# A change to a kernel

A Trainium2 kernel in raw Bass. Each change is traced through the code before it is run; then its result is given, and at the end why.

## The inputs

From the reference program:

~~~python
D_MODEL = 1024
BATCH = 1
SEQ = 256
DEPTH = 2
GRID_W = 64
CTX_LEN = 256
EPS = 1e-6
ROPE_BASE = 10000.0
ATTN_BLOCK = 128
A_HEADS = 4
A_DK = 128
A_DV = 128
A_WIDTH = A_HEADS * A_DK
HGRN_CHUNK = 16
B_HEADS = 4
B_HALF = 64
B_DV = 2 * B_HALF
B_WIDTH = B_HEADS * B_DV
EVEN_IN = 5 * A_WIDTH + 3 * B_WIDTH
C_HEADS = 16
C_KV_HEADS = 4
C_HEAD_DIM = 64
C_WINDOW = 128
ODD_IN = (C_HEADS + 2 * C_KV_HEADS) * C_HEAD_DIM
N_EXPERTS = 16
N_GROUPS = 4
EXPERTS_PER_GROUP = N_EXPERTS // N_GROUPS
TOP_K = 2
D_EXPERT = 1024
MOE_BLOCK = 128
N_EVEN = (DEPTH + 1) // 2
N_ODD = DEPTH // 2
F32 = jnp.float32
DEPTH_2 = 1
F_GROUP_W = 128
F_WIDTH = D_MODEL // 2
F_GROUPS = F_WIDTH // F_GROUP_W
D_INNER = (3 * D_MODEL) // 2
SSD_HEAD_DIM = 64
SSD_HEADS = D_INNER // SSD_HEAD_DIM
SSD_GROUPS = 4
D_STATE = 128
CONV_W = 3
CHUNK = 128
CONV_CH = D_INNER + 2 * SSD_GROUPS * D_STATE
N_BRANCH = 2
P_IN = F_WIDTH + D_INNER + CONV_CH + 2 * SSD_HEADS + N_BRANCH * D_MODEL
EC_FACTOR = 2
def setup_inputs(seed=0):
    out = dict(first_inputs(seed))
    for name, value in second_inputs(seed + 1).items():
        if name != "x":
            out[name + "_2"] = value
    return out
def setup_inputs(seed=0):
    import zlib
    import numpy as np
    out = dict(_drawn_inputs(seed))
    spreads = {}
    factors = {'hgrn_lb_logits': 3.872,
     'hgrn_onorm_g': 3.215,
     'swa_sink': 8.0,
     'norm_ffn_post_2': 4.029,
     'd_skip_2': 2.953}
    for name, (base, spread) in spreads.items():
        noise = np.random.default_rng([zlib.crc32(name.encode()), seed]).standard_normal(out[name].shape)
        drawn = base * np.exp(spread * noise) if base else spread * noise
        out[name] = __import__('jax').numpy.asarray(drawn.astype(out[name].dtype))
    for name, factor in factors.items():
        out[name] = (out[name] * factor).astype(out[name].dtype)
    return out
~~~

## The kernel

This version passes the check below. Parts that the changes do not touch are left out, as marked.

~~~python
import math
import numpy as np
import concourse.bass as bass
from concourse import mybir
P = 128
D = 1024
NS = 5
SLOT = 8 * 512
F32 = mybir.dt.float32
U32 = mybir.dt.uint32
I32 = mybir.dt.int32
F32R = mybir.dt.float32r
# ... lines 13 to 18 left out
C_ID, C_LE, C_LT, C_GE, C_COS, C_SIN, C_ROT, C_NF, C_NB = 0, 128, 256, 384, 512, 768, 1024, 1152, 1280
# ... lines 20 to 76 left out
        self.sem, self.base, self.step = sem, base, step
    def __call__(self, n):
        return self.sem, self.base + self.step * (n + 1)
class Signals:
    def __init__(self, nc):
        self.nc, self.idle, self.made = nc, {}, 0
    def new(self, name, by, step=1):
        idle = self.idle.setdefault(by, [])
        if idle:
            sem, base = idle.pop(0)
        else:
            self.made += 1
            sem, base = self.nc.alloc_semaphore(f"{name}_{self.made}"), 0
        sig = Sig(sem, base, step)
        sig.by = by
        return sig
    def retire(self, total, *sigs):
        for s in sigs:
            self.idle[s.by].append((s.sem, s.base + s.step * total))
class Steps:
    def __init__(self, eng, sem):
        self.eng, self.sem, self.n = eng, sem, 0
    def add(self, ins):
        ins.then_inc(self.sem, 1)
        self.n += 1
# ... lines 102 to 111 left out
    def add(self, key, src, by, k=8, width=512):
        self.at[key] = len(self.rows)
        self.rows.append((src, by, k, width))
        self.order.append(self.count[by])
        self.count[by] += 1
# ... lines 117 to 135 left out
def program(nc, I, out):
    pe, dve, act, pool, sp = nc.tensor, nc.vector, nc.scalar, nc.gpsimd, nc.sync
    S = Signals(nc)
# ... lines 139 to 152 left out
    def tile(name, words, at, dt=F32, parts=P):
        placed[0] += 1
        return nc.alloc_sbuf_tensor_at(f"{name}_{placed[0]}", [parts, words], dt, offset=low + 4 * at)[:, :]
# ... lines 156 to 162 left out
    X = fixed("X", 4 * D).rearrange("p (c d) -> p c d", c=4)
    MOD = fixed("MOD", D, parts=12)
    KC = fixed("KC", C_KEEP + 7)[:, 0:C_KEEP]
# ... lines 166 to 176 left out
    ident = KC[:, C_ID:C_ID + P]
    PS = nc.alloc_psum_tensor("PS", [P, 4096], F32)[:, :]
    def bank(i, n=1):
        return PS[:, i * 512:(i + n) * 512]
    def room(name, words, at, dt=F32, parts=P):
        assert at + words <= ROOM, (name, at + words)
        return tile(name, words, A0 + at, dt, parts)
    def chunked(a, c):
        return a.rearrange("p (c n) -> p c n", c=c)
# ... lines 186 to 199 left out
    def mm(o, l, r, start, stop, **kw):
        return pe.matmul(o, l, r, start=start, stop=stop, **kw)
    W = Pieces()
    def cols(w, n, k0=0, k=8, width=512):
        return w[k0:k0 + k * P, n:n + width].rearrange("(c p) n -> p c n", p=P)
    ada, win, wo = I["ada_w"], I["even_w_in"][0], I["even_w_out"][0]
    moe = {"g": I["moe_w_gate"], "u": I["moe_w_up"], "d": I["moe_w_down"]}
    def add_ada(tag, w, js):
        for h in range(2):
            for j in js:
                W.add((tag, j, h), cols(w, 1024 * j + 512 * h), "pe")
    PAIRS = (("g", 0), ("g", 1), ("u", 0), ("u", 1), ("d", 0), ("d", 1))
    add_ada("ada0", ada[0], range(2))
    for n in range(4):
        W.add(("in", n), cols(win, 512 * n), "dve")
    add_ada("ada0", ada[0], range(2, 6))
    add_ada("ada1", ada[1], range(6))
    for n in range(4, 8):
        W.add(("in", n), cols(win, 512 * n), "dve")
    for n in range(2):
        W.add(("wo", n), cols(wo, 512 * n), "dve")
    def add_half_rows(key, w):
        for h in range(2):
            W.add(key + (h,), cols(w, 0, k0=512 * h, k=4, width=D), "dve", k=4, width=D)
# ... lines 224 to 230 left out
    for n in range(3):
        W.add(("qkv", n), cols(I["odd_w_qkv"][0], 512 * n), "pe")
    add_ada("ada2", I["w_mod_2"][0], range(6))
    for n in range(2):
        W.add(("owo", n), cols(I["odd_w_out"][0], 512 * n), "pe")
    moe1 = len(W.rows)
    for e in range(16):
        for m, h in PAIRS:
            W.add((1, e, m, h), cols(moe[m][1, e], 0, k0=512 * h, k=4, width=D), "pe", k=4, width=D)
    end1 = len(W.rows)
    w2 = I["w_in_2"][0]
    W.add(("dt", 0), cols(w2, 4608, width=48), "pe", width=48)
    for n in (4, 0, 1, 2, 3):
        W.add(("xbc", n), cols(w2, 2048 + 512 * n), "pe" if n == 4 else "dve")
    for n in range(3):
        W.add(("z", n), cols(w2, 512 + 512 * n), "dve")
    W.add(("uf", 0), cols(w2, 0), "dve")
    for h in range(2):
        W.add(("sso", 0, h), cols(I["w_ssd_out_2"][0], 512 * h), "dve")
        W.add(("sso", 1, h), cols(I["w_ssd_out_2"][0], 512 * h, k0=1024, k=4), "dve", k=4)
    for h in range(2):
        W.add(("four", h), cols(I["w_fourier_2"][0], 512 * h, k=4), "pe", k=4)
    for n in (0, 2, 1, 3):
        W.add(("gate", n), cols(w2, 4656 + 512 * n), "dve")
    for h in range(2):
        W.add(("wout", h), cols(I["w_out_2"][0], 512 * h), "dve")
    moe2 = len(W.rows)
# ... lines 258 to 267 stand in the diff
    W.place(range(3), end1, moe2)
    W.place((), moe2, end2, extra=(3, 4, 8, 11, 9), once=(9,), first=moe2 + 3, going=moe2 - 3)
    landed_sems = [nc.alloc_semaphore(f"piece_landed_{n}") for n in range(12)]
    used = S.new("piece_used", "pe")
    cut_high = S.new("cut_high", "act")
    cut_low = S.new("cut_low", "dve")
    unit_done = S.new("unit_done", "pe")
    wide_slots = {}
    def piece(key):
        n = W.at[key]
        s, (_, _, k, width) = W.slot[n], W.rows[n]
        a = ring_t[:, s * SLOT:(s + 1) * SLOT] if s < NS else wide_slots[s]
        return chunked(a[:, 0:k * width], k), n
# ... lines 281 to 287 left out
    def consumed(n):
        return used(W.order[n])
# ... lines 290 to 297 left out
    def half_rows(m, mt):
        return [((0, m, mt, h), q) for h in range(2) for q in range(4)]
# ... lines 300 to 307 left out
    def sync_pieces(start, end):
        for n in range(start, end):
            src, by, k, width = W.rows[n]
# ... lines 311 to 315 left out
            dst, _ = piece(next_key[n])
            sp.dma_start(dst, src).then_inc(landed(n)[0], 16)
    next_key = {n: key for key, n in W.at.items()}
    class Cut:
        def __init__(self, first, n, bufs, source=None, sigs=None):
            self.first, self.n, self.bufs = first, n, bufs
            self.source = source
            self.high, self.low, self.done = sigs or (cut_high, cut_low, unit_done)
        def weights(self, i):
            if self.source:
                return self.source(i)
            return piece_unit(*units[self.first + i])
        def through(self, i):
            return self.done(self.first + i)
        def scalar(self, i):
# ... lines 331 to 334 left out
            if i >= len(self.bufs):
                act.wait_ge(*self.done(self.first + i - len(self.bufs)))
            act.copy(self.bufs[i % len(self.bufs)][0], w).then_inc(self.high.sem, 1)
        def vector(self, i):
            if i >= self.n:
                return
            w, _ = self.weights(i)
            high, low = self.bufs[i % len(self.bufs)]
            dve.wait_ge(*self.high(self.first + i))
            dve.tensor_tensor(low, w, high.bitcast(F32), ALU.subtract).then_inc(self.low.sem, 1)
        def tensor_T(self, i, outs, parts, q):
            h, l = (two(a) for a in self.bufs[i % len(self.bufs)])
            xh, xl = parts
            pe.wait_ge(*self.low(self.first + i))
            for j, o in enumerate(outs):
# ... lines 350 to 356 left out
        def tensor(self, i, outs, parts, q, first, last):
            h, l = (two(a) for a in self.bufs[i % len(self.bufs)])
            pe.wait_ge(*self.low(self.first + i))
            for o, (th, tl) in zip(outs, parts):
                for c in range(2):
                    s_, e_ = first and c == 0, last and c == 1
# ... lines 363 to 366 left out
        def tensor_row(self, i, outs, parts, k):
            h, l = (two(a) for a in self.bufs[i % len(self.bufs)])
            xh, xl = (a[:, k, :] for a in parts)
            pe.wait_ge(*self.low(self.first + i))
            for j, o in enumerate(outs):
                mm(o, xh, h[:, j, :], k == 0, False)
                mm(o, xh, l[:, j, :], False, False)
            for j, o in enumerate(outs):
# ... lines 375 to 380 left out
    def normed(chunks, shift, scale, U, HT, rs, squares, there=(), mod_there=()):
# ... lines 382 to 396 left out
        class stage:
            def scalar():
                if squares is not None:
                    for s in there:
                        act.wait_ge(*s)
                    for i, c in enumerate(chunks):
                        if i:
                            act.wait_ge(*squared(i - 1))
                        act.activation(squares, X[:, c, :], ACT.Square, accum_out=rs[:, i:i + 1]).then_inc(squared.sem, 1)
# ... lines 406 to 408 left out
                for i in range(1, n, 2):
                    act.mul(U[:, chunks[i], :], X[:, chunks[i], :], rs[:, i:i + 1]).then_inc(odd_made.sem, 1)
# ... lines 411 to 426 left out
            def vector_rows():
# ... lines 428 to 430 left out
                for i in range(0, n, 2):
                    dve.tensor_scalar(U[:, chunks[i], :], X[:, chunks[i], :], rs[:, i:i + 1], None, ALU.mult).then_inc(even_made.sem, 1)
# ... lines 433 to 485 left out
    MODS = []
    for tag, half, bias, gains, dst, js in (
            ("ada0", 0, I["ada_b"][0], ((2, I["norm_mix_g"][0]), (8, I["norm_ffn_g"][0])), None, range(2)),
            ("ada0", 0, I["ada_b"][0], ((2, I["norm_mix_g"][0]), (8, I["norm_ffn_g"][0])), M0, range(2, 6)),
            ("ada1", 0, I["ada_b"][1], ((2, I["norm_mix_g"][1]), (8, I["norm_ffn_g"][1])), M1, range(6)),
            ("ada2", 1, I["b_mod_2"][0], ((2, I["norm_mix_pre_2"][0]), (4, I["norm_mix_post_2"][0]),
                                          (8, I["norm_ffn_pre_2"][0]), (10, I["norm_ffn_post_2"][0])), M2, range(6))):
# ... lines 493 to 507 left out
    def mod_gpsimd(u):
        _, _, bias, gains, _, _, h = MODS[u]
        _, GB, br = mod_tiles(u)
# ... lines 511 to 519 left out
        for row, g in gains:
            for r in range(2):
                pool.dma_start(GB[row + r:row + r + 1, :], to_row(g)[:, sl]).then_inc(loaded.sem, 16)
    def mod_tensor(u):
        tag, half, _, _, _, js, h = MODS[u]
        sums, _, br = mod_tiles(u)
        groups, whole = mod_banks(u)
        for j in js:
# ... lines 528 to 535 left out
            last.then_inc(used.sem, 1)
# ... lines 537 to 547 left out
    def mod_vector(u):
        tag, _, _, _, dst, js, h = MODS[u]
        sums, GB, _ = mod_tiles(u)
        for _ in js:
# ... lines 552 to 559 left out
    def mod_scalar(u):
        _, _, _, _, dst, js, h = MODS[u]
        _, GB, _ = mod_tiles(u)
        for _ in js:
            yield
        act.wait_ge(*mod_done(u))
        act.dma_start(dst[:, 512 * h:512 * h + 512], GB).then_inc(mod_out.sem, 16)
        yield
    def all_of(g):
        for _ in g:
# ... lines 570 to 582 left out
    def front_sync():
# ... lines 584 to 587 left out
        sp.dma_start(X[:, 0:2, :], I["x"][0].rearrange("(c p) d -> p c d", p=P)).then_inc(x_in.sem, 16)
        sp.dma_start(X[:, 2:4, :], I["ctx"][0].rearrange("(c p) d -> p c d", p=P)).then_inc(x_in.sem, 16)
        sync_pieces(0, end0)
    def front_tensor():
        pe.wait_ge(*c_in(3))
        pe.wait_ge(*consts_in(0))
        pe.transpose(bank(7)[:, 0:32], c_rows, ident[0:32, 0:32]).then_inc(c_turned.sem, 1)
# ... lines 595 to 636 left out
    Q, FF, FB = (fm(room(n, 2048, 2048 * i)) for i, n in enumerate(("Q", "FF", "FB")))
# ... lines 638 to 661 left out
    def part_scalar(HT, HP, q):
        sl = slice(2 * q, 2 * q + 2)
        act.copy(HP[0][:, sl, :], HT[:, sl, :]).then_inc(part_high.sem, 1)
# ... lines 665 to 668 left out
    def project_a_scalar():
# ... lines 670 to 677 left out
        for n in range(3):
# ... lines 679 to 683 left out
            for h in range(4):
                dst = (Q, FF, FB)[n][:, :, h, :]
# ... lines 686 to 694 left out
    def project_a_vector():
# ... lines 696 to 721 left out
        for n in range(3):
# ... lines 723 to 726 left out
            if n == 0:
                vs.settle(dve.tensor_tensor(t8, lg[:, 0:8], lg[:, 8:16], ALU.max))
                vs.settle(dve.tensor_tensor(t8, t8, lg[:, 16:24], ALU.max))
                dve.tensor_tensor(l3, l3, t8.unsqueeze(1).to_broadcast([P, 3, 8]), ALU.subtract).then_inc(lb_taken.sem, 1)
# ... lines 731 to 746 left out
    def project_a_tensor():
# ... lines 748 to 750 left out
        pe.transpose(bank(7)[:, 0:24], lbr[0:24, :], ident[0:24, 0:24]).then_inc(lb_turned.sem, 1)
# ... lines 752 to 795 left out
    def level_tiles(d, step, l):
        e2, _, ee, kk, qq, _, _, _ = hgrn_tiles[d]
# ... lines 798 to 800 left out
    def hgrn_vector(d):
        _, lt, _, _, _, A_, tA, Sf = hgrn_tiles[d]
# ... lines 803 to 827 left out
        for step, c in enumerate(chunk_order(d)):
# ... lines 829 to 831 left out
            for i in range(10):
# ... lines 833 to 836 left out
                if i < 7:
# ... lines 838 to 845 left out
                    e, _ = level_tiles(d, step, l)
# ... lines 847 to 890 left out
    def hgrn_scalar(d):
        _, lt, _, _, _, A_, tA, Sf = hgrn_tiles[d]
# ... lines 893 to 906 left out
        for step, c in enumerate(chunk_order(d)):
            _, cum = keys_and_sums(d, c)
# ... lines 909 to 939 left out
            act.copy(tA, hgrn_bank(d, 10 * step + 7)).then_inc(R["t_taken"].sem, 1)
            yield
    def hgrn_tensor(d):
        _, lt, _, _, _, A_, tA, Sf = hgrn_tiles[d]
# ... lines 944 to 951 left out
        for step, c in enumerate(chunk_order(d)):
            Qf = Q[:, c, :, :].rearrange("p h t -> p (h t)")
            kt_, _ = keys_and_sums(d, c)
# ... lines 955 to 1040 left out
    G = chunked(room("G", 2048, 0), 4)
# ... lines 1042 to 1047 left out
    def onorm_scalar():
        act.dma_start(HT.rearrange("p c t -> p (c t)"), HD).then_inc(ht_in.sem, 16)
        act.dma_start(X[:, 0:2, :], I["x"][0].rearrange("(c p) d -> p c d", p=P)).then_inc(x_back.sem, 16)
        act.dma_start(X[:, 2:4, :], I["ctx"][0].rearrange("(c p) d -> p c d", p=P)).then_inc(x_back.sem, 16)
# ... lines 1052 to 1072 left out
    def onorm_gpsimd():
        after_meeting(pool, 2)
        pool.wait_ge(*mod_out(3))
        pool.dma_start(MOD[4:12, :], M0[4:12, :]).then_inc(mod_back.sem, 16)
# ... lines 1077 to 1100 left out
    NZ = XROWS // P
    def project_b_gpsimd():
# ... lines 1103 to 1107 left out
        for dst, n in [(XP, n) for n in range(NZ)] + [(YP, n) for n in range(16, NZ)]:
            pool.dma_start(dst[n * P:(n + 1) * P, :].rearrange("p (a b) -> p a b", a=4),
                           zeros.unsqueeze(1).to_broadcast([P, 4, 256])).then_inc(xp_zero.sem, 16)
    def project_b_scalar():
        for q in range(4):
            act.copy(HP2[0][:, 2 * q:2 * q + 2, :], HT[:, 2 * q:2 * q + 2, :]).then_inc(part_high.sem, 1)
# ... lines 1114 to 1130 left out
    def project_b_vector():
        def rope(dst, i, b):
# ... lines 1133 to 1135 left out
            dve.tensor_tensor(dst, dst, rope_t, ALU.add).then_inc(roped.sem, 1)
# ... lines 1137 to 1142 left out
        for n in range(4):
            for q in range(4):
                cutB.vector(4 * n + q + 2)
            if n == 0:
# ... lines 1147 to 1154 left out
                dve.tensor_reduce(l2, two(lt), AX.X, ALU.add).then_inc(lam_summed.sem, 1)
# ... lines 1156 to 1175 left out
    def project_b_tensor():
        def rope(src, i, b):
            pe.wait_ge(*raw(i))
            mm(b[:, 0:256], KC[:, C_ROT:C_ROT + P], src, True, True).then_inc(rope_made.sem, 1)
# ... lines 1180 to 1206 left out
    YC = chunked(room("YC", 2048, 2048), 4)
# ... lines 1208 to 1215 left out
    even_taken, odd_taken, y_taken = S.new("even_taken", "dve"), S.new("odd_taken", "act"), S.new("y_taken", "dve")
# ... lines 1217 to 1227 left out
    def diff_tensor():
        def scores(u):
            qi, h = divmod(u, 4)
            k0, nk = keys_of(qi)
# ... lines 1232 to 1237 left out
        def turn(u):
# ... lines 1239 to 1241 left out
            if u > 1:
                pe.wait_ge(*(even_taken, odd_taken)[u % 2](u // 2 - 1))
# ... lines 1244 to 1246 left out
        def values(u):
            qi, h = divmod(u, 4)
            k0, nk = keys_of(qi)
            pe.wait_ge(*(even_taken, odd_taken)[u % 2](u // 2))
# ... lines 1251 to 1276 left out
    def diff_vector():
# ... lines 1278 to 1299 left out
        def keep(u):
            if u % 4 == 3:
                dve.wait_ge(*valued(u))
                first = inv[:, 2 * u - 6:2 * u + 2].rearrange("p (h m) -> p h m", m=2)[:, :, 0:1]
# ... lines 1304 to 1336 left out
    gate_spread, gate_taken = S.new("gate_spread", "pe"), S.new("gate_taken", "dve")
# ... lines 1338 to 1340 left out
    def wo_tensor():
        for t in range(8):
            c, src = t // 2, (G, YC)[t % 2]
# ... lines 1344 to 1407 left out
    def routed(layer, chunks, BL, zeroed, resume):
# ... lines 1409 to 1429 left out
        chance, row_turned, row_made = S.new("chances", "act"), S.new("row_turned", "pe"), S.new("row_made", "act")
# ... lines 1431 to 1571 left out
        if wide:
            xeT = [[by8(room("xeT", 1024, 2048 * i + 1024 * j, F32R)) for j in range(2)] for i in range(2)]
            hidT = [by8(room("hidT", 1024, 4096 + 1024 * j, F32R)) for j in range(2)]
# ... lines 1575 to 1578 left out
        else:
            xeT = [by8(room("xeT", 512, 512 * i)) for i in range(2)]
            hidT = [by8(room("hidT", 512, 1024 + 512 * i)) for i in range(2)]
# ... lines 1582 to 1585 left out
        class Blocks:
# ... lines 1587 to 1608 left out
            def __getitem__(self, at):
                m, mt, h = at
# ... lines 1611 to 1616 left out
            def unit(self, i):
                m, j = divmod(i, 24)
                w, there, _ = self[m, "gud"[j // 8], j // 4 % 2]
# ... lines 1620 to 1663 left out
        def wide_product(B, m, mt, ks=range(8)):
            first = 2 * "gud".index(mt)
# ... lines 1666 to 1672 left out
        def wide_cuts_scalar(B, m, mt, ks=range(8), end=24 * 16):
# ... lines 1674 to 1676 left out
        def wide_cuts_vector(B, m, mt, ks=range(8), end=24 * 16):
# ... lines 1678 to 1800 left out
        def narrow_pair(B, m, mt, T, b):
            for part in range(2):
                w, there, _ = B[m, mt, part]
# ... lines 1804 to 1958 left out
        gate_spread, scaled = S.new("gate_spread", "pe"), S.new("scaled", "act")
# ... lines 1960 to 1989 left out
        def combine_vector():
            for i, c in enumerate(chunks):
# ... lines 1992 to 1996 left out
                dve.tensor_tensor(X[:, c, :], X[:, c, :], a, ALU.add).then_inc(gained.sem, 1)
# ... lines 1998 to 2009 left out
    mod_there, _, _ = routed(0, allc, P, xp_zero(2 * NZ - 17), (end0, moe1 + NS))
# ... lines 2011 to 2040 left out
    def qkv_tensor():
# ... lines 2042 to 2054 left out
        for u in range(14):
# ... lines 2056 to 2068 left out
            last.then_inc(used.sem if u in (3, 7, 13) else projected.sem, 1)
# ... lines 2070 to 2074 left out
    def qkv_scalar():
        for u in range(14):
# ... lines 2077 to 2079 left out
            else:
                act.copy(qkv_dst(u), bank(u % 4)[:, 0:512 if u < 10 else 256]).then_inc(raw.sem, 1)
    def qkv_vector():
        dve.tensor_tensor(twice, ident[:, 0:64].unsqueeze(1).to_broadcast([P, 2, 64]),
                          ident[:, 64:P].unsqueeze(1).to_broadcast([P, 2, 64]), ALU.add).then_inc(twice_made.sem, 1)
# ... lines 2085 to 2111 left out
    even_taken, odd_taken, y_taken = S.new("even_taken", "dve"), S.new("odd_taken", "act"), S.new("y_taken", "act")
# ... lines 2113 to 2118 left out
    def window_tensor():
# ... lines 2120 to 2135 left out
        def values(p):
            qi, h, g, us = pair_of(p)
            if p % 2:
                pe.wait_ge(*odd_taken(3 * g + 2))
                pe.wait_ge(*even_taken(g))
# ... lines 2141 to 2148 left out
    def window_scalar():
# ... lines 2150 to 2158 left out
        def take(p):
            qi, h, g, us = pair_of(p)
            for i, u in enumerate(us):
                if u % 4 < 3:
# ... lines 2163 to 2165 left out
                    act.copy(aT[g % 2][:, u % 4 * 512:u % 4 * 512 + 512], bank(4 + i)).then_inc(odd_taken.sem, 1)
        def keep(p):
            qi, h, g, us = pair_of(p)
            if p % 2:
                act.wait_ge(*valued(g))
                act.copy(YT1[:, h // 2 - 1:h // 2 + 1, qi * P:(qi + 1) * P], two(value_bank(g))).then_inc(y_taken.sem, 1)
        return staggered_turns(16, exps, None, take, keep)
    def window_vector():
# ... lines 2174 to 2193 left out
        def take(p):
            qi, h, g, us = pair_of(p)
            if p % 2:
# ... lines 2197 to 2199 left out
                dve.tensor_copy(aT[g % 2][:, 1536:2048], bank(5)).then_inc(even_taken.sem, 1)
# ... lines 2201 to 2217 left out
    xc = (0, 1)
    gate_row = room("gate_row", D, 4096)
    branch = [room("branch", 512, 5120 + 512 * i) for i in range(2)]
    gate_spread, gate_taken = S.new("gate_spread", "pe"), S.new("gate_taken", "dve")
    projected, added, gained = S.new("projected", "pe"), S.new("added", "dve"), S.new("gained", "dve")
    x_squared = S.new("x_squared", "act")
    def owo_tensor():
        for h in range(2):
            last = mm(bank(6 + h), ident[0:12, 4:5].to_broadcast([12, P]), MOD[:, h * 512:h * 512 + 512], True, True)
        last.then_inc(gate_spread.sem, 1)
        for h in range(2):
            w, n = piece(("owo", h))
            pe.wait_ge(*landed(n))
            for c in xc:
                for k in range(8):
                    last = mm(bank(4 * (1 - h) + c), YT1[:, k, c * P:(c + 1) * P], w[:, k, :], k == 0, k == 7)
                last.then_inc(used.sem if c else projected.sem, 1)
    def owo_scalar():
        ready_table(ACT.Sqrt)
        for c in xc:
# ... lines 2238 to 2240 left out
            act.activation(SQ, X[:, c, :], ACT.Square, accum_out=XS[:, c:c + 1]).then_inc(x_squared.sem, 1)
    def owo_vector():
        dve.wait_ge(*gate_spread(0))
        dve.tensor_copy(gate_row, bank(6, 2)).then_inc(gate_taken.sem, 1)
        dve.wait_ge(*gate_taken(0))
        for h in range(2):
            sl = slice(h * 512, h * 512 + 512)
            for c in xc:
# ... lines 2249 to 2252 left out
                dve.tensor_tensor(branch[c], bank(4 * (1 - h) + c), gate_row[:, sl], ALU.mult).then_inc(added.sem, 1)
                dve.wait_ge(*added(k))
                dve.tensor_tensor(X[:, c, sl], X[:, c, sl], branch[c], ALU.add).then_inc(gained.sem, 1)
# ... lines 2256 to 2265 left out
    def second_inputs_gpsimd():
        pool.dma_start(X[:, 2:4, :], I["ctx_2"][0].rearrange("(c p) d -> p c d", p=P)).then_inc(x2_in.sem, 16)
# ... lines 2268 to 2290 left out
    def last_norm_scalar():
# ... lines 2292 to 2294 left out
        for i, c in enumerate((2, 3, 0, 1)):
# ... lines 2296 to 2299 left out
            act.activation(SQ, X[:, c, :], ACT.Square, accum_out=rs2[:, c:c + 1]).then_inc(x2_squared.sem, 1)
# ... lines 2301 to 2329 left out
    even_taken, odd_taken = S.new("even_taken", "dve"), S.new("odd_taken", "act")
# ... lines 2331 to 2343 left out
    def conv_tensor():
        def convolve(i):
# ... lines 2346 to 2348 left out
            if i < 4:
# ... lines 2350 to 2354 left out
                last.then_inc(used.sem if i == 3 else conv_made.sem, 1)
# ... lines 2356 to 2365 left out
        def turn(i):
            ch = chunk_at(i)
            if ch < 16:
                pe.wait_ge(*conv_silu(i))
                if ch > 1:
                    pe.wait_ge(*(even_taken, odd_taken)[ch % 2](ch // 2 - 1))
# ... lines 2372 to 2384 left out
        pe.transpose(bank(6)[:, 0:80], cwr[0:80, :], ident[0:80, 0:80]).then_inc(cw_turned.sem, 1)
# ... lines 2386 to 2390 left out
        last.then_inc(used.sem, 1)
        staggered(20, convolve, None, turn, sums)
    def conv_scalar():
        def scale(i):
            ch = chunk_at(i)
            T = 512 if ch < 16 else 256
# ... lines 2397 to 2403 left out
        def silu(i):
            ch = chunk_at(i)
            T = 512 if ch < 16 else 256
            act.wait_ge(*conv_done(i))
            act.activation(conv_dst(ch)[:, 0:T], cv[ch % 4][:, 0:T], ACT.Silu).then_inc(conv_silu.sem, 1)
        def take(i):
            ch = chunk_at(i)
            if ch < 16 and ch % 2:
                act.wait_ge(*conv_turned(ch))
                act.copy(turn_dst(ch), chunked(bank(5), 4)).then_inc(odd_taken.sem, 1)
# ... lines 2414 to 2431 left out
    def conv_vector():
        def mix(i):
            ch = chunk_at(i)
            T = 512 if ch < 16 else 256
# ... lines 2436 to 2450 left out
        def take(i):
            ch = chunk_at(i)
            if ch < 16 and ch % 2 == 0:
                dve.wait_ge(*conv_turned(ch))
                dve.tensor_copy(turn_dst(ch), chunked(bank(4), 4)).then_inc(even_taken.sem, 1)
# ... lines 2456 to 2478 left out
        dve.tensor_tensor(v4(DA), v4(DT), alog.unsqueeze(1).to_broadcast([P, 4, 48]), ALU.mult).then_inc(dt_made.sem, 1)
# ... lines 2480 to 2499 left out
    STATES = (("to", 0, 2, True), ("to", 1, 3, True), ("to", 0, 3, False), ("to", 1, 2, False), ("from", 0, 0, True),
# ... lines 2501 to 2508 left out
        for k, (way, d, c, first) in enumerate(STATES):
# ... lines 2510 to 2521 left out
    def states_scalar():
        act.copy(unit_mask, ident)
        act.copy(far_mask, KC[:, C_NF:C_NF + 2 * P])
        for k, (_, d, c, _) in enumerate(STATES[0:2]):
# ... lines 2526 to 2529 left out
        for n in (4, 5):
            _, d, c, _ = STATES[into[n]]
# ... lines 2532 to 2536 left out
    def states_vector():
        def weigh(n):
            _, d, c, _ = STATES[into[n]]
# ... lines 2540 to 2546 left out
        for k, (way, d, c, first) in list(enumerate(STATES))[2:]:
# ... lines 2548 to 2627 left out
    def within_vector(c):
        def weigh(u):
# ... lines 2630 to 2634 left out
            both = dd.rearrange("p (h d t) -> p h d t", h=2, d=2)
# ... lines 2636 to 2638 left out
        def add(u):
            g = u // 3
            if u % 3 == 2:
                y = Y2[:, c, g * 384:(g + 1) * 384]
                dve.wait_ge(*y_made(12 * c + u))
                dve.tensor_tensor(y, y, bank(4 + g % 2)[:, 0:384], ALU.add).then_inc(y_added.sem, 1)
# ... lines 2645 to 2671 left out
    SB = chunked(room("SB", 2 * D, 10240), 2)
    FBR = chunked(room("FBR", 2 * D, 4096), 2)
# ... lines 2674 to 2697 left out
    m_turned, gate_spread = S.new("m_turned", "pe"), S.new("gate_spread", "pe")
# ... lines 2699 to 2722 left out
    def mix_tensor():
# ... lines 2724 to 2783 left out
        for h in range(2):
            w, n = piece(("four", h))
            pe.wait_ge(*landed(n))
            for c in xc:
                for k in range(4):
                    last = mm(four_bank(h, c), FT[:, k, c * P:(c + 1) * P], w[:, k, :], k == 0, k == 3)
                last.then_inc(used.sem if c else four_made.sem, 1)
# ... lines 2791 to 2812 left out
        last.then_inc(gate_spread.sem, 1)
    def mix_scalar():
# ... lines 2815 to 2817 left out
        def high_y(ts):
            for t in ts:
                act.wait_ge(*y_turned(t))
                act.copy(y_dst(t, 0), chunked(bank(t), 4)).then_inc(y_high.sem, 1)
        def high_merged(g):
            for t in (2 * g, 2 * g + 1):
                act.wait_ge(*m_turned(t))
                act.copy(m_dst(t, 0), chunked(m_bank(t), 4)).then_inc(m_high.sem, 1)
# ... lines 2826 to 2844 left out
        act.copy(UF[:, 1, :], bank(7)).then_inc(uf_taken[1].sem, 1)
        high_y(range(3, 6))
        cuts((18,))
        for g in (1, 3):
            act.wait_ge(*v_made(g))
            act.copy(V1[:, g, :], v_bank(g)).then_inc(v_taken[1].sem, 1)
        cuts(range(19, 25))
        act.wait_ge(*cutM.through(21))
        act.copy(SB[:, 1, 0:512], bank(3)).then_inc(s_taken[1].sem, 1)
        for g in (1, 3):
            act.wait_ge(*ft_made(g))
            act.copy(FT[:, g, :], v_bank(g)[:, 0:256]).then_inc(ft_taken[1].sem, 1)
        cuts(range(25, 28))
        act.wait_ge(*cutM.through(27))
        act.copy(SB[:, 1, 512:1024], bank(5)).then_inc(s_taken[1].sem, 1)
        cuts(range(28, 31))
        for h in range(2):
            act.wait_ge(*four_there(h, 1))
            act.copy(FBR[:, 1, 512 * h:512 * h + 512], four_bank(h, 1)).then_inc(four_taken[1].sem, 1)
# ... lines 2864 to 2877 left out
        for h in range(2):
            act.wait_ge(*cutM.through(47 + 4 * h))
            act.copy(SB[:, 1, h * 512:h * 512 + 512], bank(OUT_BANKS[h] + 1)).then_inc(out_taken[1].sem, 1)
# ... lines 2881 to 2887 left out
        for c in xc:
# ... lines 2889 to 2891 left out
            act.activation(SQ, X[:, c, :], ACT.Square, accum_out=XS[:, c:c + 1]).then_inc(x_squared.sem, 1)
    def mix_vector():
# ... lines 2894 to 2947 left out
        for j, n in enumerate(GATES):
# ... lines 2949 to 2952 left out
            for c in xc:
                k = 2 * j + c
                src = (FBR, SB)[n // 2][:, c, sl]
                dve.wait_ge(*gate_sig(k))
                if n < 2:
                    dve.tensor_tensor(src, src, gt2[c], ALU.mult).then_inc(gate_used.sem, 1)
                else:
                    vs.settle(dve.tensor_tensor(src, src, gt2[c], ALU.mult))
                    dve.wait_ge(*gate_used(k - 2))
                    dve.tensor_tensor(FBR[:, c, sl], FBR[:, c, sl], src, ALU.add).then_inc(gate_used.sem, 1)
# ... lines 2963 to 2972 left out
        dve.wait_ge(*gate_spread(0))
        for c in xc:
            vs.settle(dve.scalar_tensor_tensor(out=SB[:, c, :], in0=SB[:, c, :], scalar=rs[:, c:c + 1], in1=bank(0, 2),
                                               op0=ALU.mult, op1=ALU.mult))
            dve.tensor_tensor(X[:, c, :], X[:, c, :], SB[:, c, :], ALU.add).then_inc(gained.sem, 1)
# ... lines 2978 to 2984 left out
    S.retire(1, y_scaled, y_rooted, gate_spread, out_scaled, out_rooted, *uf_taken)
# ... lines 2986 to 2988 left out
    small_top[0] = 0
    rs, rw = small(8), small(256)
    af, rm, pt = small(32), small(2), small(32)
    XE = chunked(room("XE", 8 * 512, 0), 8)
    SWT = chunked(room("SWT", 1024, 4096), 4)
    YEf = room("YE", 4 * D, 5120)
    YE = chunked(YEf, 4)
    H, HT2 = chunked(room("H", 2 * D, 13312), 2), chunked(X[:, 2:4, :].rearrange("p c d -> p (c d)"), 8)
    HH, HL = chunked(room("H_high", 2 * D, 13312, F32R), 2), [room("H_low", D, at, F32R) for at in (16640, 4096)]
# ... lines 2998 to 3003 stand in the diff
    hidT = [chunked(room("hidT", D, 13312 + D * i), 8) for i in range(2)]
    F2, gate_row = chunked(room("F2", 2 * D, 0), 2), room("gate_row", D, 15616)
    rw_in, rw_set = S.new("router_in", "pool_q", 16), S.new("router_set", "pool")
    parts_made, parts_kept = S.new("logit_parts", "pe"), S.new("logit_parts_kept", "dve")
# ... lines 3008 to 3013 stand in the diff
    af_exped = S.new("affinity_exped", "act")
    even_taken, odd_taken = S.new("even_taken", "dve"), S.new("odd_taken", "act")
    a3 = two(af)
    after_mix = met[pe].n
    norm3 = normed(xc, 6, 8, H, HT2, XS, None)
    def choice_gpsimd():
        after_meeting(pool, after_mix)
# ... lines 3021 to 3026 stand in the diff
        sync_pieces(moe2 + 3, end2)
    def choice_tensor():
        pe.wait_ge(*rw_in(0))
        for s in norm3.ready:
            pe.wait_ge(*s)
        for k in range(8):
            q = k % 4
            last = mm(bank(0)[32 * q:32 * q + 32, 0:256], chunked(rw, 8)[:, k, :], HT2[:, k, :], k < 4, k > 3, skip_group_check=True)
        last.then_inc(parts_made.sem, 1)
        for t in range(4):
# ... lines 3037 to 3043 left out
            for j in range(4):
                last = pe.transpose(b[:, j * P:(j + 1) * P], HT2[:, 4 * g + j, c * P:(c + 1) * P], ident)
            last.then_inc(row_turned.sem, 1)
        pe.wait_ge(*af_made(0))
        for c in xc:
            last = pe.transpose(bank(5)[0:16, c * P:(c + 1) * P], af[:, c * 16:c * 16 + 16], ident)
        last.then_inc(af_turned.sem, 1)
        pe.wait_ge(*placed_(0))
        for c in xc:
            last = pe.transpose(bank(6)[:, c * 16:c * 16 + 16], m16[0:16, 256 + c * P:256 + (c + 1) * P], ident[0:16, 0:16])
        last.then_inc(pz_turned.sem, 1)
        pe.wait_ge(*picked(1))
        pe.wait_ge(*row_made(3))
        def rows_of(part, k, first, last_):
            for c in xc:
                ins = mm(bank(k), part(c)[:, k * P:(k + 1) * P], SS[:, c, :, :].rearrange("p e s -> p (e s)"),
                         first and c == 0, last_ and c == 1)
            return ins
        for k in XE_BANKS[:4]:
            rows_of(lambda c: HH[:, c, :], k, True, False)
        pe.wait_ge(*row_low(3))
        for i, k in enumerate(XE_BANKS):
# ... lines 3066 to 3077 stand in the diff
        act.activation(af, af, ACT.Exp).then_inc(af_exped.sem, 1)
        for t in range(4):
            c, g = divmod(t, 2)
            act.wait_ge(*row_turned(t))
            act.copy(HH[:, c, 512 * g:512 * g + 512], bank(ROW_BANKS[t])).then_inc(row_made.sem, 1)
        for i in (1, 3, 5, 7):
# ... lines 3084 to 3091 stand in the diff
        dve.wait_ge(*parts_made(0))
        dve.tensor_copy(parts, bank(0)[:, 0:256]).then_inc(parts_kept.sem, 1)
        dve.wait_ge(*logits(0))
        vs.settle(dve.tensor_copy(af, bank(4)[:, 0:32]))
        vs.settle(dve.tensor_reduce(rm, a3, AX.X, ALU.max))
        dve.tensor_tensor(a3, a3, rm.unsqueeze(2).to_broadcast([P, 2, 16]), ALU.subtract).then_inc(shifted.sem, 1)
        dve.wait_ge(*af_exped(0))
        vs.settle(dve.tensor_reduce(rm, a3, AX.X, ALU.add))
        vs.settle(dve.reciprocal(rm, rm))
        dve.tensor_tensor(a3, a3, rm.unsqueeze(2).to_broadcast([P, 2, 16]), ALU.mult).then_inc(af_made.sem, 1)
# ... lines 3102 to 3114 left out
        for c in xc:
            dve.tensor_tensor(
                SS[:, c, :, :], KC[:, C_IOTA:C_IOTA + 32].unsqueeze(1).to_broadcast([P, 16, 32]),
                pt[:, c * 16:c * 16 + 16].unsqueeze(2).to_broadcast([P, 16, 32]), ALU.is_equal).then_inc(picked.sem, 1)
        dve.wait_ge(*row_turned(3))
        for t in range(4):
            c, g = divmod(t, 2)
            sl = slice(512 * g, 512 * g + 512)
            dve.wait_ge(*row_made(t))
            dve.tensor_tensor(HL[c][:, sl], bank(ROW_BANKS[t]), HH[:, c, sl].bitcast(F32), ALU.subtract).then_inc(row_low.sem, 1)
        dve.wait_ge(*picked(1))
        for c in xc:
            dve.tensor_tensor(SW[:, c, :, :], SS[:, c, :, :].bitcast(F32), a3[:, c, :].unsqueeze(2).to_broadcast([P, 16, 32]),
                              ALU.mult).then_inc(sw_made.sem, 1)
        for i in (0, 2, 4, 6):
# ... lines 3130 to 3137 stand in the diff
    norm3.scalar()
    norm3.vector()
    choice_tensor()
    choice_scalar()
    choice_vector()
# ... lines 3143 to 3205 stand in the diff
        ready_table(ACT.Sqrt)
        act.wait_ge(*summed(0))
        for c in xc:
            if c:
                act.wait_ge(*f_squared(0))
            act.activation(hid[0], bank(2 * c, 2), ACT.Square, accum_out=rs[:, c:c + 1]).then_inc(f_squared.sem, 1)
        act.wait_ge(*f_scaled(0))
        act.activation(rs[:, 0:2], rs[:, 0:2], ACT.Sqrt).then_inc(f_rooted.sem, 1)
        for c in xc:
            act.wait_ge(*finished(c))
# ... lines 3216 to 3223 stand in the diff
                t, sl = 2 * g + h, slice(h * 512, h * 512 + 512)
                dve.wait_ge(*consumed(W.at[2, 4 * g + 3, "u", 1]))
                dve.wait_ge(*silu_(t))
                dve.tensor_tensor(hid[i][:, sl], hid[i][:, sl], bank(6 + h), ALU.mult).then_inc(hidden.sem, 1)
            for h in range(2):
                dve.wait_ge(*h_turned(2 * g + h))
                dve.tensor_copy(hidT[i][:, 4 * h:4 * h + 4, :], chunked(bank(6 + h), 4)).then_inc(h_taken.sem, 1)
        dve.wait_ge(*f_squared(1))
        dve.tensor_scalar(rs[:, 0:2], rs[:, 0:2], 1.0 / D, EPS, ALU.mult, ALU.add).then_inc(f_scaled.sem, 1)
        dve.wait_ge(*f_rooted(0))
        vs.settle(dve.reciprocal(rs[:, 0:2], rs[:, 0:2]))
        dve.wait_ge(*gate_taken(0))
        for c in xc:
            vs.settle(dve.scalar_tensor_tensor(out=F2[:, c, :], in0=bank(2 * c, 2), scalar=rs[:, c:c + 1], in1=gate_row,
                                               op0=ALU.mult, op1=ALU.mult))
            dve.tensor_tensor(X[:, c, :], X[:, c, :], F2[:, c, :], ALU.add).then_inc(finished.sem, 1)
# ... lines 3240 to 3261 left out
~~~

## The check

Each version is built for the chip and then run in the instruction-level simulator with its race detector on. The run must end, and the outputs must be finite and agree with the reference within bounds. A version can fail by a data race, a semaphore race, a deadlock, NaN or inf, wrong values, a read of memory that it has not written, or a refusal by the build. The simulator fills memory that was never written with NaN and refuses most reads of bytes that still belong to an earlier tile. The race detector takes semaphore waits and drains, with what follows from them, as order. Queue order serves between TensorE's matmuls and transposes, except in the row-tile case below; on another engine it does not order a compute instruction's write after an earlier compute instruction's read, whatever the distance. It also counts as data races, when nothing orders them, two engines on one PSUM bank and 32-partition quadrant, reads included; two matmuls from different row tiles of one tiling mode into one bank and quadrant; and two Pool instructions in which different Q7 cores both read or both write the same 16 partitions, the cores being counted from each operand's start partition. A wait on an engine's compute instruction covers its earlier compute instructions. Most reads of SBUF or PSUM bytes last written under another tensor's name are refused, padding included.

## Change 1, to the kernel above

~~~diff
--- before.py
+++ after.py
@@ -258,10 +258,9 @@
     last_experts = {"g": I["w_e_gate_2"], "u": I["w_e_up_2"], "d": I["w_e_down_2"]}
     for g in range(4):
         for m in "gud":
-            for e0 in (4 * g, 4 * g + 2):
+            for e in range(4 * g, 4 * g + 4):
                 for h in range(2):
-                    for e in (e0, e0 + 1):
-                        W.add((2, e, m, h), cols(last_experts[m][0, e], 0, k0=512 * h, k=4, width=D), "pe", k=4, width=D)
+                    W.add((2, e, m, h), cols(last_experts[m][0, e], 0, k0=512 * h, k=4, width=D), "pe", k=4, width=D)
     end2 = len(W.rows)
     W.place(range(NS), 0, end0)
     W.place(range(NS), end0, end1, extra=(5, 6, 7, 10), first=moe1 + NS)
@@ -2998,6 +2997,8 @@
     parts = room("logit_parts", 256, 15360)
     SS = room("SS", 1024, 15616, F32R).rearrange("p (c e s) -> p c e s", c=2, e=16)
     SW = X[:, 2, :].rearrange("p (c e s) -> p c e s", c=2, e=16)
+    SWR = X[:, 3, :].rearrange("p (c e s) -> p c e s", c=2, e=16)
+    SWRT = chunked(room("SWRT", 1024, 16640), 4)
     m16 = room("m16", 528, 17664)
     wide_slots[8], wide_slots[9], wide_slots[11] = room("ring", SLOT, ROOM - SLOT), YEf, room("ring", SLOT, 9216)
     hid = [X[:, 2 + i, :] for i in range(2)]
@@ -3008,6 +3009,7 @@
     row_turned, row_made, row_low = S.new("row_turned", "pe"), S.new("row_made", "act"), S.new("row_low", "dve")
     logits, af_turned, pz_turned, xe_made, sw_turned = (S.new(n, "pe") for n in (
         "logits", "affinity_turned", "places_turned", "xe_made", "sw_turned"))
+    sw_moved = S.new("sw_moved", "pool")
     shifted, af_made, placed_, picked, sw_made = (S.new(n, "dve") for n in (
         "shifted", "affinities", "places", "picked", "sw_made"))
     ROW_BANKS, XE_BANKS = (1, 2, 3, 7), (0, 4, 5, 6, 1, 2, 3, 7)
@@ -3021,6 +3023,10 @@
         pool.memset(rw, 0.0).then_inc(rw_set.sem, 1)
         pool.wait_ge(*rw_set(0))
         pool.dma_start(chunked(rw, 8)[:, :, 0:16], I["w_router_2"][0].rearrange("(c p) e -> p c e", p=P)).then_inc(rw_in.sem, 16)
+        pool.wait_ge(*sw_made(1))
+        by_group = lambda a: a.rearrange("p c (g k) s -> p (c g) (k s)", k=4)
+        pool.tensor_copy(by_group(SWR)[:, :, 32:P], by_group(SW)[:, :, 0:96]).then_inc(sw_moved.sem, 1)
+        pool.tensor_copy(by_group(SWR)[:, :, 0:32], by_group(SW)[:, :, 96:P]).then_inc(sw_moved.sem, 1)
     def choice_sync():
         sync_pieces(moe2, moe2 + 3)
         after_meeting(sp, after_mix)
@@ -3066,12 +3072,6 @@
             if i > 3:
                 rows_of(lambda c: HH[:, c, :], k, True, False)
             rows_of(lambda c: HL[c], k, False, True).then_inc(xe_made.sem, 1)
-        pe.wait_ge(*sw_made(1))
-        for c in xc:
-            pe.wait_ge(*even_taken(2 * c))
-            for i in range(4):
-                last = pe.transpose(bank(c)[:, i * P:(i + 1) * P], SW[:, c, 4 * i:4 * i + 4, :].rearrange("p e s -> p (e s)"), ident)
-            last.then_inc(sw_turned.sem, 1)
     def choice_scalar():
         ready_table(ACT.Exp)
         act.wait_ge(*shifted(0))
@@ -3084,8 +3084,6 @@
             k = XE_BANKS[i]
             act.wait_ge(*xe_made(i))
             act.copy(XE[:, k, :], bank(k)).then_inc(odd_taken.sem, 1)
-        act.wait_ge(*sw_turned(1))
-        act.copy(SWT[:, :, P:2 * P], chunked(bank(1), 4)).then_inc(odd_taken.sem, 1)
     def choice_vector():
         for s in norm3.ready:
             dve.wait_ge(*s)
@@ -3130,8 +3128,6 @@
             k = XE_BANKS[i]
             dve.wait_ge(*xe_made(i))
             dve.tensor_copy(XE[:, k, :], bank(k)).then_inc(even_taken.sem, 1)
-        dve.wait_ge(*sw_turned(0))
-        dve.tensor_copy(SWT[:, :, 0:P], chunked(bank(0), 4)).then_inc(even_taken.sem, 1)
     choice_gpsimd()
     choice_sync()
     norm3.tensor()
@@ -3143,63 +3139,75 @@
     for eng in (pe, act, dve):
         meet(eng)
     S.retire(1, parts_made, parts_kept, rw_set, logits, af_turned, pz_turned, shifted, af_made, placed_, af_exped)
-    S.retire(2, picked, sw_made, sw_turned)
+    S.retire(2, picked, sw_made)
     S.retire(8, xe_made)
-    S.retire(4, row_turned, row_made, row_low)
-    S.retire(5, even_taken, odd_taken)
+    S.retire(4, row_turned, row_made, row_low, even_taken, odd_taken)
     silu_, hidden, h_turned, h_taken = S.new("silu", "act"), S.new("hidden", "dve"), S.new("h_turned", "pe"), S.new("h_taken", "dve")
     ye_taken, summed = S.new("ye_taken", "act"), S.new("tokens_summed", "pe")
-    gate_spread, gate_taken = S.new("gate_spread", "pe"), S.new("gate_taken", "dve")
+    gate_spread, gate_taken, sw_taken = S.new("gate_spread", "pe"), S.new("gate_taken", "act"), S.new("sw_taken", "act")
     f_squared, f_scaled, f_rooted = S.new("f_squared", "act"), S.new("f_scaled", "dve"), S.new("f_rooted", "act")
     finished, out_stored = S.new("finished", "dve"), S.new("out_stored", "act_q", 16)
     def experts_tensor():
-        def pair(b, T, g, j, mt):
-            for part in range(2):
-                both = [piece((2, 4 * g + k, mt, part)) for k in (j, j + 1)]
-                for _, n in both:
+        def product(b, T, g, mt):
+            for k in range(4):
+                if g == 0 and mt == "g" and k > 1:
+                    shares_tensor((SW, SWR)[k - 2], 2 * k - 4)
+                for part in range(2):
+                    w, n = piece((2, 4 * g + k, mt, part))
                     pe.wait_ge(*landed(n))
-                for i in range(4):
-                    c = 4 * part + i
-                    for h in range(2):
-                        for k, (w, _) in zip((j, j + 1), both):
-                            first = 32 * k if mt == "d" else 32 * (4 * g + k)
-                            last = mm(bank(b + h)[32 * k:32 * k + 32, :], T[:, c, first:first + 32],
+                    for i in range(4):
+                        c = 4 * part + i
+                        first = 32 * ((k + part) % 4) if mt == "d" else 32 * (4 * g + k)
+                        for h in range(2):
+                            row = 32 * ((k + h) % 4)
+                            last = mm(bank(b + h)[row:row + 32, :], T[:, c, first:first + 32],
                                       w[:, i, 512 * h:512 * h + 512], c == 0, c == 7)
-                            if i == 3 and h:
-                                last.then_inc(used.sem, 1)
-        for h in range(2):
-            last = mm(bank(h), ident[0:12, 10:11].to_broadcast([12, P]), MOD[:, h * 512:h * 512 + 512], True, True)
-        last.then_inc(gate_spread.sem, 1)
+                    last.then_inc(used.sem, 1)
+        def shares_tensor(src, b):
+            pe.wait_ge(*(sw_moved(1) if b else sw_made(1)))
+            for c in xc:
+                for g in range(4):
+                    last = pe.transpose(bank(b + c)[:, g * P:(g + 1) * P], src[:, c, 4 * g:4 * g + 4, :].rearrange("p e s -> p (e s)"), ident)
+            last.then_inc(sw_turned.sem, 1)
         for g in range(4):
             i = g % 2
             if g:
                 pe.wait_ge(*ye_taken(2 * g - 1))
-            for j in (0, 2):
-                pair(4, XE, g, j, "g")
+            product(4, XE, g, "g")
             if g:
                 pe.wait_ge(*h_taken(2 * g - 1))
-            for j in (0, 2):
-                pair(6, XE, g, j, "u")
+            product(6, XE, g, "u")
+            if g == 0:
+                pe.wait_ge(*sw_taken(3))
+                for h in range(2):
+                    last = mm(bank(2 + h), ident[0:12, 10:11].to_broadcast([12, P]), MOD[:, h * 512:h * 512 + 512], True, True)
+                last.then_inc(gate_spread.sem, 1)
             for h in range(2):
                 pe.wait_ge(*hidden(2 * g + h))
                 for k in range(4):
                     last = pe.transpose(bank(6 + h)[:, k * P:(k + 1) * P], hid[i][:, h * 512 + k * P:h * 512 + (k + 1) * P], ident)
                 last.then_inc(h_turned.sem, 1)
             pe.wait_ge(*h_taken(2 * g + 1))
-            for j in (0, 2):
-                pair(4, hidT[i], g, j, "d")
+            product(4, hidT[i], g, "d")
             if g == 0:
                 pe.wait_ge(*gate_taken(0))
             for h in range(2):
                 pe.wait_ge(*ye_taken(2 * g + h))
                 for c in xc:
-                    last = mm(bank(2 * c + h), SWT[:, g, c * P:(c + 1) * P], YE[:, g, h * 512:h * 512 + 512], g == 0, g == 3)
+                    last = mm(bank(2 * c + h), (SWT, SWRT)[h][:, g, c * P:(c + 1) * P], YE[:, g, h * 512:h * 512 + 512], g == 0, g == 3)
         last.then_inc(summed.sem, 1)
     def experts_scalar():
+        for r, dst in enumerate((SWT, SWRT)):
+            act.wait_ge(*sw_turned(r))
+            for c in xc:
+                act.copy(dst[:, :, c * P:(c + 1) * P], chunked(bank(2 * r + c), 4)).then_inc(sw_taken.sem, 1)
         for g in range(4):
             for h in range(2):
                 act.wait_ge(*consumed(W.at[2, 4 * g + 3, "g", 1]))
                 act.activation(hid[g % 2][:, h * 512:h * 512 + 512], bank(4 + h), ACT.Silu).then_inc(silu_.sem, 1)
+            if g == 0:
+                act.wait_ge(*gate_spread(0))
+                act.copy(gate_row, bank(2, 2)).then_inc(gate_taken.sem, 1)
             for h in range(2):
                 act.wait_ge(*consumed(W.at[2, 4 * g + 3, "d", 1]))
                 act.copy(YE[:, g, h * 512:h * 512 + 512], bank(4 + h)).then_inc(ye_taken.sem, 1)
@@ -3216,8 +3224,6 @@
             act.dma_start(out[0, c * P:(c + 1) * P, :], X[:, c, :]).then_inc(out_stored.sem, 16)
         act.wait_ge(*out_stored(1))
     def experts_vector():
-        dve.wait_ge(*gate_spread(0))
-        dve.tensor_copy(gate_row, bank(0, 2)).then_inc(gate_taken.sem, 1)
         for g in range(4):
             i = g % 2
             for h in range(2):
~~~

### Trace

1. Hunks in order.
 - W order for the last experts: now g, m, e, h.
 - New tiles: SWR = X[:, 3, :], and SWRT, 1024 words at 16640.
 - New signal sw_moved ("pool").
 - choice_gpsimd: two Pool copies, SW to SWR.
 - choice_tensor, choice_scalar and choice_vector lose the share transposes (banks 0, 1) and the SWT copies.
 - Retires: sw_turned is dropped; even_taken and odd_taken go from 5 to 4.
 - gate_taken moves to "act"; sw_taken ("act") is new.
 - experts_tensor: product replaces pair and rotates row blocks by h; shares_tensor uses banks 0 to 3; the gate broadcast moves to banks 2, 3.
 - experts_scalar gains the share copies and the gate_row copy; experts_vector loses the latter.

2. Piece order. Does the consuming order match W? product runs k 0..3, then part 0..1, for mt "g", "u", "d". The list runs e = 4g..4g+3, then h 0..1, in the same m order. Each piece has one `last.then_inc(used.sem, 1)`, on its i=3, h=1 matmul. The count stays 8 per (g, m) and keeps list order, so `consumed(W.at[2, 4 * g + 3, "g", 1])` is the last piece of a product. PE matmuls complete in program order, so that wait covers both banks. Slots come from row numbers, and the number of rows is the same. Only one landed piece is now needed at a time, so ring demand does not rise.

3. Rotation. With h=1, expert k lands in row 32*((k+1)%4) of bank b+1: k=0 to 32, k=2 to 96, k=3 to 0. "g" and "u" rotate alike, so `hid[i][:, sl] * bank(6 + h)` pairs the same expert. The transposes of hid columns 512.. fill hidT chunks 4..7 with token columns rotated by one. "d" reads chunk c = 4*part+i at `32 * ((k + part) % 4)`: part 1, k=3 reads columns 0..31, which is expert 3. The down output again puts h=1 rows at (k+h)%4, so YE's second half is rotated. The sum uses `(SWT, SWRT)[h]`. SWR receives SW[0:96] at 32:128 and SW[96:128] at 0:32, so expert k sits in block (k+1)%4. These agree.

4. PSUM flags. Each expert owns one quadrant of each bank; c==0 starts and c==7 stops. A start clears bank × quadrant, so no other expert's sum is cut. The lhsT is 128 partitions by 32 columns, so these are column tiles spanning all rows; different column tiles may share a bank. Each trip of k writes all four quadrants over k=0..3 in both banks, so Silu reads no unwritten row.

5. SWR's bytes. X[:, 3, :] is also chunks 4..7 of HT2. Could Pool overwrite HT2 while PE reads it? Pool executes `pool.wait_ge(*sw_made(1))`. DVE makes SW after `dve.wait_ge(*row_turned(3))`, and PE issued the logit products and the row transposes of HT2 no later than that signal's instruction. Closed by that DVE wait. The same wait already guarded X[:, 2, :].

6. Pool copies. Shapes are [128, 8, 96] and [128, 8, 32]. For SW, c steps 512 and g steps 128, so (c g) merges into one step of 128. Both operands are fp32 SBUF starting at partition 0, so each Q7 core keeps its own 16 partitions, and the two copies write disjoint columns. PE reads SWR after sw_moved(1), which needs both increments. rw_in's DMA is issued before Pool blocks, so the router products cannot starve.

7. Later writers of the share bytes. Act writes hid[0] = X[:, 2, :] at g=0. Its earlier `act.wait_ge(*sw_turned(r))`, r=1, follows the PE transposes of SW and SWR, and PE waited on sw_moved(1) first, so Pool's read of SW is also ordered. hid[1] = X[:, 3, :] is written at g=1, later still.

8. A retired signal still waited on. `S.retire(2, picked, sw_made)` comes before PE's sw_made(1) wait is emitted, and Pool is not in the three-engine meeting. Could a new DVE signal on that semaphore meet these waits? The semaphore stands at base+2 already. The earliest experts_vector increment is hidden(0), after consumed "u" of group 0, which PE reaches only after its sw_made(1) and sw_moved(1) waits; sw_moved comes after Pool's own wait. So reuse increments are ordered behind both waits, whichever idle semaphore is popped.

9. Retire totals. even_taken now has XE i = 0, 2, 4, 6 and odd_taken 1, 3, 5, 7: four each. The removed `pe.wait_ge(*even_taken(2 * c))` and the SWT waits guarded banks 0 and 1. The transposes now come after `meet(eng)` on PE, Act and DVE, which separates the XE evacuations. The body of meet is left out. sw_turned and sw_moved are simply never retired. The semaphore total cannot be formed, but growth is about one.

10. Tile space. SWRT covers 16640..17664, the former HL[0]; m16 starts at 17664 and gate_row ends at 16640. HL[0] is read by PE before the meeting. SWT covers 4096..5120, below YE. Act writes all 4 × 256 words of both under their own names before PE reads. Could ring slot 8 at ROOM-SLOT overlap SWRT? ROOM is left out; m16's end at 18192 is a lower bound, so a printed line does not settle this. HL[0] was already live on these bytes while sync_pieces(moe2+3, ...) streamed, and no printed line shows an overlap.

11. Act order at g=0. sw_turned(0): copies banks 0, 1; sw_turned(1): copies banks 2, 3; sw_taken reaches 4. PE meanwhile writes banks 4, 5 and then 6, 7, and banks 2, 3 while Act may read 0, 1: no shared bank. Then Silu, `act.wait_ge(*gate_spread(0))`, the gate_row copy, then YE.

12. Gate broadcast. PE waits sw_taken(3) before writing banks 2, 3, so Act's reads there are finished. Its K=12 differs in row tiling from the transposes, but sw_turned(1) and sw_taken(3) have already ordered those. The sum into banks 0..3 waits gate_taken(0), incremented after Act reads banks 2, 3. SS, the earlier owner of gate_row's bytes, was last read before the meeting. DVE still executes `dve.wait_ge(*gate_taken(0))` before using gate_row.

13. Deadlock question. PE's sw_taken(3) needs Act's first four copies, which need only PE's transposes inside the first "g" product. Act's gate_spread wait needs PE past the "u" product; PE's hidden(0) needs DVE, which needs silu_(0), issued by Act before the gate wait. PE's gate_taken(0) needs gate_spread, already issued. DVE's removed wait blocked nothing else. No cycle; g=1..3 adds no new wait.

14. Weighing. No fault found. The riskiest new access is Pool's write of X[:, 3, :] over HT2, closed by sw_made(1) behind `dve.wait_ge(*row_turned(3))`; next is the reuse of sw_made's semaphore, closed by step 8. What remains open is ROOM and meet, both left out. The forecast is that the version passes.

Verdict before the run: it passes the check (chance of passing: 86 in 100).

### Result

The version passed the check. It also gave the right result on a Trainium2 chip.

## Why change 1 passed

A near version failed with a data race:

~~~text
RaceCondition: Single-core race (core 0)
WRITE(X_2_50) without proper synchronization with prior op READ(X_2_50) which is Pool instruction #180, but this WRITE is only synchronized with Pool instructions through #178.
Prior Instruction I-21578 :  PL TensorCopy wait:S[mod_kept_28]>=25 out=[dt.float32@X_2_50_set+3104:[[4096, 128], [128, 8], [1, 96]]] in=[dt.float32@X_2_50_set+2048:[[4096, 128], [128, 8], [1, 96]]]  update:S[sw_moved_104]++1
Current Instruction I-22950 : ACT Activation wait:S[piece_used_1]>=149 out=[dt.float32@X_2_50_set+2048:[[4096, 128], [1, 512]]] in=[dt.float32@PS_set+2048:[[4096, 128], [1, 512]], 0, 1, 0] func=ActivationFunctionType.Silu  update:S[squared_19]++1
~~~

From that version to this one (the hunks that bear on the fault; one other is left out):

~~~diff
--- before.py
+++ after.py
@@ -3151,4 +3151,6 @@
         def product(b, T, g, mt):
             for k in range(4):
+                if g == 0 and mt == "g" and k > 1:
+                    shares_tensor((SW, SWR)[k - 2], 2 * k - 4)
                 for part in range(2):
                     w, n = piece((2, 4 * g + k, mt, part))
@@ -3163,4 +3165,5 @@
                     last.then_inc(used.sem, 1)
         def shares_tensor(src, b):
+            pe.wait_ge(*(sw_moved(1) if b else sw_made(1)))
             for c in xc:
                 for g in range(4):
@@ -3185,12 +3188,8 @@
                     last = pe.transpose(bank(6 + h)[:, k * P:(k + 1) * P], hid[i][:, h * 512 + k * P:h * 512 + (k + 1) * P], ident)
                 last.then_inc(h_turned.sem, 1)
-            if g == 0:
-                pe.wait_ge(*sw_moved(1))
-                pe.wait_ge(*gate_taken(0))
-                shares_tensor(SWR, 2)
             pe.wait_ge(*h_taken(2 * g + 1))
             product(4, hidT[i], g, "d")
             if g == 0:
-                pe.wait_ge(*sw_taken(3))
+                pe.wait_ge(*gate_taken(0))
             for h in range(2):
                 pe.wait_ge(*ye_taken(2 * g + h))
@@ -3199,4 +3198,8 @@
         last.then_inc(summed.sem, 1)
     def experts_scalar():
+        for r, dst in enumerate((SWT, SWRT)):
+            act.wait_ge(*sw_turned(r))
+            for c in xc:
+                act.copy(dst[:, :, c * P:(c + 1) * P], chunked(bank(2 * r + c), 4)).then_inc(sw_taken.sem, 1)
         for g in range(4):
             for h in range(2):
@@ -3206,8 +3209,4 @@
                 act.wait_ge(*gate_spread(0))
                 act.copy(gate_row, bank(2, 2)).then_inc(gate_taken.sem, 1)
-                for r, dst in enumerate((SWT, SWRT)):
-                    act.wait_ge(*sw_turned(r))
-                    for c in xc:
-                        act.copy(dst[:, :, c * P:(c + 1) * P], chunked(bank(2 * r + c), 4)).then_inc(sw_taken.sem, 1)
             for h in range(2):
                 act.wait_ge(*consumed(W.at[2, 4 * g + 3, "d", 1]))
~~~

The weak point is `X[:, 2, :]`. It holds SW, which Pool copies into SWR, and it is also `hid[0]`, which Act overwrites with the first Silu. Queue order on one engine says nothing about another engine, so Act needs a wait that follows the Pool copies.

Here `shares_tensor` runs inside the first "g" product. PE takes `sw_made(1)` at k=2 and `sw_moved(1)` at k=3, both before that product's last piece. Act's `consumed(W.at[2, 4 * g + 3, "g", 1])` therefore already implies both Pool copies. Act also takes `sw_turned(r)`, r=0 and 1, before its first Silu.

In the near version `pe.wait_ge(*sw_moved(1))` came only after the h_turned transposes, and Act's `sw_turned` waits stood after the Silu. The message names that pair: Pool #180 reads X at 2048 (8 groups of 96, the first SWR copy), and Act's Silu from bank 4 writes 512 words at 2048 after only a `piece_used` wait. Act was ordered with Pool through #178 only. The offset and bank fit h=0; that it is g=0 is likely, since by g=2 PE had taken `sw_moved(1)`.

The deciding rule, that waits and what follows from them count as order, is in the stated check. The pairing comes from the code and the message.

The trace in hindsight. Step 7 decided the case: it put Act's write of `hid[0]` behind `sw_turned` r=1 and so behind `sw_moved(1)`, which is the pair the near version's message names. Step 14 ranks the HT2 overwrite as riskiest; step 5 closes it through `row_turned(3)`. Recounted and right: 8 increments per product, SWRT 16640 to 17664, m16 to 18192, even_taken and odd_taken at 4 each. Steps 8 and 9 lean on the left-out body of `meet`, and step 10 on the left-out ROOM. The pass settles the slot 8 overlap and the semaphore reuse as the checker sees them, and the chip run gave the right result.

To carry over. When Pool is given a new read of a buffer that another engine later reuses under a second name, check that the overwriting engine's wait before its first write follows from Pool's completion signal, directly or through another engine.
